# A change to a kernel

A Trainium2 kernel in Tile. Each change is traced through the code before it is run; then its result is given, and at the end why.

## The inputs

From the reference program:

~~~python
D_MODEL = 1024
BATCH = 1
SEQ = 512
DEPTH = 2
N_MIXERS = 3
MEM_LEN = 256
DA_HEADS = 8
DA_HEAD_DIM = 64
DA_QBLOCK = 128
ROPE_THETA = 10000.0
POOL_WINDOWS = (2, 4, 8, 16)
POOL_GROUPS = len(POOL_WINDOWS)
POOL_GROUP_DIM = D_MODEL // POOL_GROUPS
RET_HEADS = 4
RET_QK_DIM = D_MODEL // RET_HEADS
RET_V_DIM = 2 * RET_QK_DIM
RET_CHUNK = 128
XA_HEADS = 4
XA_HEAD_DIM = D_MODEL // XA_HEADS
D_FF = 2816
DEEPNORM_ALPHA = (2 * DEPTH) ** 0.25
DEEPNORM_BETA = (8 * DEPTH) ** -0.25
LN_EPS = 1e-5
N_DA = len(range(0, DEPTH, N_MIXERS))
N_POOL = len(range(1, DEPTH, N_MIXERS))
N_RET = len(range(2, DEPTH, N_MIXERS))
kernel_name = "hybrid_diffattn_pool_retention_deepnorm"
_drawn_inputs = setup_inputs
def setup_inputs(seed: int = 0) -> dict:
    key = jax.random.key(seed)
    ks = jax.random.split(key, 24)
    f32 = jnp.float32
    D, F = D_MODEL, D_FF
    nrm = lambda k, shape, std: jax.random.normal(k, shape, f32) * std
    x = nrm(ks[0], (BATCH, SEQ, D), 1.0)
    mem = nrm(ks[1], (BATCH, MEM_LEN, D), 1.0)
    offset = jax.random.randint(ks[2], (BATCH, 1), 0, 4096, dtype=jnp.int32)
    positions = (jnp.arange(SEQ, dtype=jnp.int32)[None, :] + offset).astype(jnp.int32)
    ffn_w_in = nrm(ks[3], (DEPTH, 2, D, 2 * F), D ** -0.5)
    ffn_w_out = nrm(ks[4], (DEPTH, 2, F, D), F ** -0.5 * DEEPNORM_BETA)
    ln_g = 1.0 + nrm(ks[5], (DEPTH, 4, D), 0.02)
    ln_b = nrm(ks[6], (DEPTH, 4, D), 0.02)
    da_w_qkv = nrm(ks[7], (N_DA, D, 3 * DA_HEADS * 2 * DA_HEAD_DIM), D ** -0.5)
    da_w_o = nrm(ks[8], (N_DA, DA_HEADS * 2 * DA_HEAD_DIM, D),
                 (DA_HEADS * 2 * DA_HEAD_DIM) ** -0.5 * DEEPNORM_BETA)
    da_lam_q = nrm(ks[9], (N_DA, 2, DA_HEAD_DIM), 0.1)
    da_lam_k = nrm(ks[10], (N_DA, 2, DA_HEAD_DIM), 0.1)
    da_subln_g = 1.0 + nrm(ks[11], (N_DA, 2 * DA_HEAD_DIM), 0.02)
    pool_w = nrm(ks[12], (N_POOL, POOL_GROUPS, POOL_GROUP_DIM, POOL_GROUP_DIM),
                 POOL_GROUP_DIM ** -0.5 * DEEPNORM_BETA)
    pool_b = nrm(ks[13], (N_POOL, POOL_GROUPS, POOL_GROUP_DIM), 0.02)
    pool_scale = 1.0 + nrm(ks[14], (N_POOL, D), 0.02)
    ret_w_qkvg = nrm(ks[15], (N_RET, D, 2 * RET_HEADS * RET_QK_DIM + 2 * RET_HEADS * RET_V_DIM),
                     D ** -0.5)
    ret_w_o = nrm(ks[16], (N_RET, RET_HEADS * RET_V_DIM, D),
                  (RET_HEADS * RET_V_DIM) ** -0.5 * DEEPNORM_BETA)
    xa_wq = nrm(ks[17], (DEPTH, D, D), D ** -0.5)
    xa_wkv = nrm(ks[18], (DEPTH, D, 2 * D), D ** -0.5)
    xa_wo = nrm(ks[19], (DEPTH, D, D), D ** -0.5 * DEEPNORM_BETA)
    return {"x": x, "mem": mem, "positions": positions,
            "ffn_w_in": ffn_w_in, "ffn_w_out": ffn_w_out, "ln_g": ln_g, "ln_b": ln_b,
            "da_w_qkv": da_w_qkv, "da_w_o": da_w_o, "da_lam_q": da_lam_q,
            "da_lam_k": da_lam_k, "da_subln_g": da_subln_g,
            "pool_w": pool_w, "pool_b": pool_b, "pool_scale": pool_scale,
            "ret_w_qkvg": ret_w_qkvg, "ret_w_o": ret_w_o,
            "xa_wq": xa_wq, "xa_wkv": xa_wkv, "xa_wo": xa_wo}
def setup_inputs(seed=0):
    import zlib
    import numpy as np
    out = dict(_drawn_inputs(seed))
    spreads = {}
    factors = {'da_lam_q': 8.0, 'da_subln_g': 23.537, 'pool_b': 4.029, 'pool_scale': 25.197}
    for name, (base, spread) in spreads.items():
        noise = np.random.default_rng([zlib.crc32(name.encode()), seed]).standard_normal(out[name].shape)
        drawn = base * np.exp(spread * noise) if base else spread * noise
        out[name] = __import__('jax').numpy.asarray(drawn.astype(out[name].dtype))
    for name, factor in factors.items():
        out[name] = (out[name] * factor).astype(out[name].dtype)
    return out
~~~

## The kernel

This version passes the check below. Parts that the changes do not touch are left out, as marked.

~~~python
import math
from contextlib import ExitStack, contextmanager, nullcontext
import numpy as np
import concourse.bass as bass
import concourse.tile as tile
from concourse import mybir
F32 = mybir.dt.float32
F32R = mybir.dt.float32r
I32 = mybir.dt.int32
AF = mybir.ActivationFunctionType
ALU = mybir.AluOpType
AX = mybir.AxisListType
PSUM = bass.MemoryType.PSUM
P = 128
D = 1024
S = 512
NT = S // P
KC = D // P
DFF = 2816
# ... lines 20 to 25 left out
DA_DK = 64
XA_H = 4
# ... lines 28 to 30 left out
BAND = P + 16
V_FIRST, LEAD, GAP = 6, 6000, 900
W_SC, W_T, W_O, W_E = (1.1, 1.4, 1.8, 2.2), (0.5, 0.7, 0.9, 1.1), (0.4, 0.8, 0.6, 1.1), (0.6, 0.8)
LT, LO, LS = 2, 3, 4
HALVES = (slice(0, DA_DK), slice(DA_DK, P))
# ... lines 36 to 41 stand in the diff
INV_FREQ_BITS = (
    0x3F800000, 0x3F3FF911, 0x3F0FF59A, 0x3ED7E89B, 0x3EA1E89B, 0x3E72D423, 0x3E361887, 0x3E088D77,
    0x3DCCCCCD, 0x3D99940D, 0x3D6655C2, 0x3D2CBA15, 0x3D0186E3, 0x3CC2434F, 0x3C91AD39, 0x3C5A7BF2,
    0x3C23D70A, 0x3BF5B9B0, 0x3BB8449C, 0x3B8A2E77, 0x3B4F3E38, 0x3B1B690D, 0x3AE91528, 0x3AAEC98E,
    0x3A83126F, 0x3A44948C, 0x3A136A16, 0x39DD1725, 0x39A5CB60, 0x3978A815, 0x393A7753, 0x390BD472,
)
def _two_pi_pieces():
    two_pi = 2.0 * math.pi
    pieces, rest = [], two_pi
    for bits in (11, 11, 11):
# ... lines 52 to 54 left out
        pieces.append(c)
        rest -= c
    pieces.append(rest)
    return pieces
def shape_constants():
# ... lines 60 to 62 left out
    quarter, half, e = (p // 32) % 2, (p // 16) % 2, p % 16
# ... lines 64 to 67 left out
    for g, w in enumerate(WINDOWS):
# ... lines 69 to 75 left out
def drain(units):
    for _ in units:
        pass
def few(units, n):
    for _ in range(n):
        next(units, None)
class Trunk:
# ... lines 83 to 89 stand in the diff
            self.nc.vector.tensor_sub(lo, src, hi.bitcast(F32)),
        )
    def split_scaled(self, hi, lo, src, scale):
        self.nc.scalar.activation(hi, src, AF.Copy, scale=scale)
        self.nc.vector.scalar_tensor_tensor(
            lo, src, scale, hi.bitcast(F32), ALU.mult, ALU.subtract
        )
    def act(self, tag, shape=(P, S), dtype=F32R):
        return self.phase[tag].tile(list(shape), dtype, tag=tag, name=tag, bufs=self.bufs[tag])
    def pair(self, tag, shape=(P, S)):
        return self.act(tag, shape), self.act(tag, shape)
    def pool(self, name, **k):
        return self.tc.tile_pool(name=name, bufs=1, reuse_waits="tile", **k)
    def pad(self, ctx, nbytes):
        if nbytes:
            pool = ctx.enter_context(self.pool("pad"))
# ... lines 106 to 111 left out
    def phase_pool(self, gain, spare, **bufs):
        self.gain, self.spare, self.bufs, self.phase = gain, spare, bufs, {}
        with ExitStack() as ctx:
            for t in bufs:
                if t == "_x":
                    self.to_x(ctx)
                else:
                    self.phase[t] = ctx.enter_context(self.pool(t))
            yield
    @contextmanager
    def stage_pools(self, w, raw, order):
        with ExitStack() as ctx:
            self.stage = {}
            for n in order:
                if n == "wh" == order[0]:
                    self.to_w(ctx)
                if n == "mem":
                    self.to_x(ctx)
                self.stage[n] = ctx.enter_context(self.pool(n))
            self.banks = {n: ctx.enter_context(self.pool(n, space=PSUM)) for n in ("px", "py", "yz")}
            self.w_bufs, self.raw_bufs, self.aux_turn = w, raw, 0
            yield
    def raw_tile(self, shape, tag="raw"):
        return self.stage[tag].tile([P] + list(shape), F32, tag=tag, name=tag, bufs=self.raw_bufs[tag])
    def mm(self, name):
        return self.mmp.tile([P, S], F32, tag="mm", name=name)
    def aux(self, name, tag=None):
        if tag is None:
            tag = list(self.banks)[self.aux_turn % 3]
            self.aux_turn += 1
        return self.banks[tag].tile([P, S], F32, tag=tag, name=name, bufs=2)
    def small(self, tag, shape=(P, 2)):
        return self.smallp.tile(list(shape), F32, tag=tag, name=tag)
    def tmp(self, tag, shape=(P, S)):
        return self.act(tag, shape, F32)
    def mm3(self, out, w, x, start, stop, again=False):
        mm = self.nc.tensor.matmul
        mm(out, w[0], x[0], start=start, stop=False, skip_group_check=again)
        mm(out, w[0], x[1], start=False, stop=False, skip_group_check=again)
        self.last_mm = mm(out, w[1], x[0], start=False, stop=stop, skip_group_check=again)
        return 3 * max(107, out.shape[-1] * 0.42)
# ... lines 153 to 158 stand in the diff
                credit -= gap * weight
                weight = next(side, WAIT)
                if weight is WAIT:
                    credit, weight = 0, 1.0
                weight = weight or 1.0
        self.clock = float("inf")
        drain(side)
    def raw(self, shape, src):
        t = self.raw_tile(shape)
        self.nc.sync.dma_start(t, src)
        return t
    def raw_cols(self, w, c0, width=256):
        raw = self.raw_tile((8, 256))
        self.last_load = self.nc.sync.dma_start(
            raw[:, :, :width], w[:, c0 : c0 + width].rearrange("(k p) n -> p k n", p=P)
        )
        return raw
    def split_weights(self, hi, lo, src):
        if not self.gates:
            return self.split(hi, lo, src)
        gate = self.gates.pop(0)
        act, dve = self.turned if gate == NT and not self.late else self.ends[min(gate, NT - 1)]
        with self.tc.issue_after(act.ins):
            self.nc.scalar.copy(hi, src)
        with self.tc.issue_after(dve.ins):
            self.nc.vector.tensor_sub(lo, src, hi.bitcast(F32))
    def hl(self, shape):
        return (
            self.stage["wh"].tile(shape, F32R, tag="wh", name="wh", bufs=self.w_bufs),
            self.stage["wl"].tile(shape, F32R, tag="wl", name="wl", bufs=self.w_bufs),
        )
    def cols(self, raw, j):
# ... lines 191 to 196 stand in the diff
            c = c0 + j * P
            self.nc.sync.dma_start(raw[:, j], w[:, c : c + P].rearrange("(k p) n -> p k n", p=P))
        return raw
    def cols_rope(self, raw, j, wait=False):
        nc = self.nc
        w = self.hl([P, 8, P])
        src = raw[:, j].rearrange("p k (m h q e) -> p (k m) q h e", m=2, h=2, q=2)
        hi, lo = (t.rearrange("p k (m q h e) -> p (k m) q h e", m=2, q=2, h=2) for t in w)
        nc.scalar.copy(hi, src)
        with self.tc.issue_after(self.turned[1].ins) if wait else nullcontext():
            for q in range(2):
                self.last_low = nc.vector.tensor_sub(
                    lo[:, :, q], src[:, :, q], hi[:, :, q].bitcast(F32)
                )
# ... lines 211 to 233 stand in the diff
                t = self.hl([P, 2, S])
                self.split_weights(t[0], t[1], raw[:, j : j + 2])
                got += [(t[0][:, i], t[1][:, i]) for i in range(2)]
        return got
    def xs(self, k, t0=0, t1=S):
        h, j = divmod(k, 4)
        return self.xh[h][:, j, t0:t1], self.xl[h][:, j, t0:t1]
    def project(self, out, w, parts=((0, S),)):
        for t0, t1 in parts:
            for k in range(KC):
                yield self.mm3(
                    out[:, t0:t1],
                    (w[0][:, k], w[1][:, k]),
                    self.xs(k, t0, t1),
                    start=k == 0,
                    stop=k == KC - 1,
                )
    def load_gains(self, layer, i):
        got = [self.tmp(tag, (P, D)) for tag in self.gain]
        for t, n in zip(got, ("ln_g", "ln_b")):
            self.nc.sync.dma_start(t, self.a[n][layer, i][None].to_broadcast([P, D]))
# ... lines 255 to 258 left out
        self.ln_next_gb = None
        self.ends = []
        self.ln_next = ("pool" if layer else "da", "xa", "ffn", "ffn")[i]
# ... lines 262 to 269 left out
    def ln_add(self, t, half, scale, ps):
        X = self.X[t][:, half * S : (half + 1) * S]
# ... lines 272 to 274 left out
    def ln_token(self, t):
        nc, X = self.nc, self.X[t]
# ... lines 277 to 280 left out
        if self.last_ln:
            cols = [slice(half * S, (half + 1) * S) for half in range(2)]
        else:
            cols = [slice(0, D)]
# ... lines 285 to 288 left out
        nc.scalar.activation(var, var, AF.Copy, scale=1.0 / D, bias=EPS * self.ln_scale**2)
# ... lines 290 to 302 left out
    def last_summed(self, c0, ps):
        nc, X, n = self.nc, self.X[NT - 1], ps.shape[-1]
# ... lines 305 to 311 left out
        nc.vector.scalar_tensor_tensor(x, x, 1.0, ps, ALU.mult, ALU.add, accum_out=e["s"][:, k : k + 1])
# ... lines 313 to 330 left out
        halves = [slice(half * S, (half + 1) * S) for half in range(2)]
# ... lines 332 to 342 left out
        for y, c in zip(self.end_y, halves):
            nc.vector.scalar_tensor_tensor(X[:, c], y, e["var"], b[:, c], ALU.mult, ALU.add)
            nc.sync.dma_start(self.out[(NT - 1) * P :, c], X[:, c])
    def summed(self, half, t, scale, ps):
        self.ln_add(t, half, scale, ps)
        if self.late and (half, t) in TURNS:
            self.turn_late(len(self.late) - 1)
        if half:
            self.ln_token(t)
    def turn_late(self, wait=0):
        while self.late[wait:]:
            t = self.late.pop(0)
            for half in range(2):
                self.turn(t, half)
    def new_xt(self):
        self.xh = [self.xtp.tile([P, 4, S], F32R, tag="xh", name="xh") for _ in range(2)]
        self.xl = [self.xtp.tile([P, 4, S], F32R, tag="xl", name="xl") for _ in range(2)]
        self.factors = self.factor_views()
    def turn(self, t, half, tag="px"):
        pt = self.aux("pt", tag if "ra" in self.stage else None).rearrange("p (c n) -> p c n", c=4)
        c0 = half * S
# ... lines 364 to 370 stand in the diff
        self.turned = self.split(hi[:, :, o], lo[:, :, o], pt)
    def queue_behind(self, ins, first):
        info = mybir.DependencyInfo(mybir.DependencyClass.NoSync, mybir.DependencyReason.DATA)
        self.tc.add_manual_dep(ins.ins, first.ins.name, info, reason="queue_behind")
    def behind(self):
        return self.tc.issue_after(self.last_mm.ins)
    @contextmanager
    def after(self, group):
        with ExitStack() as ctx:
            for i in group:
                ctx.enter_context(self.tc.issue_after(i.ins))
            yield
    def transpose4(self, pt, blocks):
        for j, b in enumerate(blocks):
            self.nc.tensor.transpose(pt[:, j], b, self.ident)
    def to_tokens(self, parts, w, k0, kn, first, last, scale, homes=(None, None)):
        nc = self.nc
        ws = [None, None]
        for half, t in LAST if last else sorted(LAST):
            c, o = slice(half * S, (half + 1) * S), slice(t * P, (t + 1) * P)
# ... lines 391 to 398 left out
            else:
                X = self.X[t][:, c]
# ... lines 401 to 403 left out
    def ffn(self, layer, j, ln, beside=()):
        w_in, w_out = self.a["ffn_w_in"][layer, j], self.a["ffn_w_out"][layer, j]
        self.seven_of, self.factors = {}, self.factor_tiles()
# ... lines 407 to 409 left out
        def start(turn):
            ups = FFN_TURNS[turn][0]
            early = (2, 1, 1) if turn == 0 else (0, 0)
            rest = self.load_rest.pop if turn == 0 and at_start else lambda: lambda: None
            got = [self.up(w_in, u, lane, early[lane], rest() if lane == 0 else None) for lane, u in enumerate(ups)]
# ... lines 415 to 421 left out
        works = start(0)
# ... lines 423 to 432 left out
        self.late = []
# ... lines 434 to 438 left out
        second = self.second_factors()
# ... lines 440 to 447 left out
        for turn in range(n):
            behind = turn == n - 1
# ... lines 450 to 469 left out
            works = coming
        drain(works[0])
    def factor_views(self):
        views = [t.rearrange("p a (b n) -> p (a b) n", n=2 * P) for t in self.xh + self.xl]
        got = [v[:, i : i + 4] for v in views for i in (0, 4)]
        return list(zip(got[:4], got[4:]))
    def factor_tiles(self):
        new = lambda: [self.act("xe", (P, 4, 2 * P)) for _ in range(3)]
        return self.factor_views() + list(zip(new(), new()))
    def second_factors(self):
        nc, F, H = self.nc, self.factors, 2 * P
        s1, a21, a11, a12 = (self.tmp("hb", (P, 4, H)) for i in range(4))
        s2 = self.tmp("sr", (P, 4, H))
# ... lines 483 to 488 left out
        def part(i, x, o=slice(0, H)):
            self.split(F[i][0][:, :, o], F[i][1][:, :, o], x)
        for t in (2, 3):
            o = slice(t % 2 * P, (t % 2 + 1) * P)
            pts = []
            for half in range(2):
                pt = self.aux("pt", (("py", "yz"), ("px", "py"))[t % 2][half])
# ... lines 496 to 508 left out
        s4 = s1
# ... lines 510 to 513 left out
        s3 = a21
# ... lines 515 to 518 left out
        nc, H = self.nc, 2 * P
        def source(row, col):
            c0 = (col - 1) * DFF + u * H
            return w[(row - 1) * S : row * S, c0 : c0 + H].rearrange("(k p) n -> p k n", p=P)
        def load(tag, *block):
            t = self.raw_tile((4, H), tag)
            self.last_load = nc.sync.dma_start(t, source(*block))
            return t
        def more(t, *block):
            nc.gpsimd.dma_start(t, source(*block), accum_op=ALU.add)
        def operand(raw):
            v = self.hl([P, 4, H])
            splits.append(self.split(v[0], v[1], raw))
            return v
        def product(ps, v, a, start=False):
            x = self.factors[a]
            if between and start and a == 0:
                for parts in (((0, 0), (0, 1)), ((1, 0),)):
                    for n in range(8):
                        j, k = divmod(n, 4)
                        for i, l in parts:
                            self.last_mm = nc.tensor.matmul(
                                ps[:, j], v[i][:, k, j * P : (j + 1) * P], x[l][:, k],
                                start=n == i == l == 0, stop=n == 7 and i == 1, skip_group_check=True,
                            )
                return
            for j in range(2):
                o = slice(j * P, (j + 1) * P)
                for k in range(4):
                    self.mm3(
                        ps[:, j], (v[0][:, k, o], v[1][:, k, o]), (x[0][:, k], x[1][:, k]),
                        start and j == k == 0, j == 1 and k == 3, True,
                    )
        bank = lambda t: t.rearrange("p (j n) -> p j n", j=2)
# ... lines 553 to 555 left out
        yz = "py" if third else "yz"
        ra = load("ra", 1, 1)
        if between:
            between()
        rc = load("rc", 2, 1)
# ... lines 561 to 572 left out
        p1 = sp()
# ... lines 574 to 585 left out
        rd = load("rc", 2, 2)
        p5 = sp()
# ... lines 588 to 594 left out
        u2 = sp()
# ... lines 596 to 616 left out
        nc, H = self.nc, 2 * P
        a11, a12, a21, a22 = hr[:, 0, :H], hr[:, 1, :H], hr[:, 0, H:], hr[:, 1, H:]
# ... lines 619 to 621 left out
        s1, s2, s3, s4 = (sr[:, i] for i in range(4))
# ... lines 623 to 631 left out
        r0 = pairs[0] * 2 * P
        rows = w[r0 : r0 + 4 * P].rearrange("(k c p) n -> p c k n", c=2, p=P)
        def load(i, c, half):
            t = self.tmp(f"b{i}", (P, 2, S))
            nc.sync.dma_start(t, rows[:, c - 1, :, (half - 1) * S : half * S])
            return t
# ... lines 638 to 640 left out
        def operand(raw):
            t = self.hl([P, 2, S])
            self.split(t[0], t[1], raw)
            return [(t[0][:, i], t[1][:, i]) for i in range(2)]
        def more(t, x):
            nc.vector.tensor_tensor(t, t, x, ALU.add)
        def product(ps, b, a, ws, start=False):
            o = slice(b * P, (b + 1) * P)
            for k in range(2):
                h, l = hs[k][a]
                self.mm3(ps, (h[:, o], l[:, o]), ws[k], start and k == 0, k == 1, not start)
# ... lines 652 to 659 left out
        ws = operand(b11)
# ... lines 661 to 667 left out
        ws = operand(b21)
# ... lines 669 to 673 left out
        ws = operand(b11)
# ... lines 675 to 682 left out
        ws = operand(b22)
# ... lines 684 to 687 left out
        ws = operand(b11)
# ... lines 689 to 693 left out
        ws = operand(b12)
# ... lines 695 to 698 left out
        ws = operand(b11)
# ... lines 700 to 703 left out
    def plain_down(self, w, layer, j, ln, beside):
        tiles = [[self.raw_tile((2, S), t) for t in ("ra", "ra", "rc")]]
        tiles.append([self.tmp(t, (P, 2, S)) for t in ("b4", "b3", "b2")])
        for half in range(2):
            for t, u in zip(tiles[half], FFN_LAST):
                src = w[u * 2 * P : (u + 1) * 2 * P, half * S : (half + 1) * S]
                self.nc.sync.dma_start(t, src.rearrange("(c p) n -> p c n", p=P))
        yield
        ws = [[], []]
        def operand(half, k):
            t = tiles[half][k]
            if half == 0:
                v = self.hl([P, 2, S])
            elif k < 2:
                v = self.pair("hb", (P, 2, S))
            else:
                v = [[self.act("ha") for c in range(2)] for _ in range(2)]
                for c in range(2):
                    self.split(v[0][c], v[1][c], t[:, c])
                ws[half].append(v)
                return
            self.split(v[0], v[1], t)
            ws[half].append([[x[:, c] for c in range(2)] for x in v])
        def product(ps, half, t, k, n=slice(0, S)):
            o = slice(t * P, (t + 1) * P)
            for c in range(2):
                h = [x[:, c, o] for x in self.seven_of[FFN_LAST[k]]]
                self.mm3(ps, h, [x[c][:, n] for x in ws[half][k]], k == c == 0, k == 2 and c == 1)
# ... lines 732 to 734 left out
        for n, (half, t) in enumerate(LAST):
# ... lines 736 to 770 left out
        drain(beside)
    def rope_tables(self):
# ... lines 773 to 813 left out
        nc.scalar.activation(Sn, r, AF.Sin, scale=self.rope[:, 1:2])
        V.scalar_tensor_tensor(k, r, -1.0, r, ALU.mult, ALU.max)
        yield
        V.tensor_scalar(k, k, -1.0, float(np.float32(math.pi / 2)), ALU.mult, ALU.add)
        nc.scalar.activation(r, k, AF.Sin)
        yield
    def lam(self):
        nc = self.nc
        lq = self.tmp("p", (P, 2, DA_DK))
        lk = self.tmp("p", (P, 2, DA_DK))
        nc.sync.dma_start(lq, self.a["da_lam_q"][0][None].to_broadcast([P, 2, DA_DK]))
        nc.sync.dma_start(lk, self.a["da_lam_k"][0][None].to_broadcast([P, 2, DA_DK]))
        nc.vector.tensor_tensor(lq, lq, lk, ALU.mult)
        d = self.ropep.tile([P, 2], F32, name="lam_d")
        nc.vector.tensor_reduce(d, lq, AX.X, ALU.add)
        nc.scalar.activation(d, d, AF.Exp)
        n = self.ropep.tile([P, 1], F32, name="nlam")
        nc.vector.tensor_sub(n, d[:, 0:1], d[:, 1:2])
        nc.vector.tensor_scalar(n, n, LAM_INIT, -1.0, ALU.add, ALU.mult)
# ... lines 833 to 839 stand in the diff
                o = (t + i) * P
                for k in range(KC):
                    yield self.mm3(ps[:, i], self.xs(k, o, o + P), ws[k], k == 0, k == KC - 1)
            self.turn_late()
            v = self.act("v", (P, 2, 2, 2, P))
            ps = ps.rearrange("p t (h n) -> p t h n", h=2)
            self.split(v[:, :, :, 0], v[:, :, :, 1], ps)
            vs += [v[:, i] for i in range(2)]
    def da_rope(self, ps):
        nc = self.nc
        t1, t2 = self.tmp("rt"), self.tmp("rt")
        nc.vector.stream_shuffle(t2, ps, [(i + 16) % 32 for i in range(32)])
        nc.vector.tensor_tensor(t1, ps, self.ropeC, ALU.mult)
        nc.gpsimd.tensor_tensor(t2, t2, self.ropeS, ALU.mult)
        nc.vector.tensor_tensor(t1, t1, t2, ALU.add)
        return t1
    def da_query(self, ps):
        nc, t = self.nc, self.da_rope(ps)
        got = [self.act("qk") for m in range(2)]
        scale = DA_DK**-0.5
        for m, q in enumerate(got):
# ... lines 861 to 866 left out
    def da_key(self, ps):
        nc, t = self.nc, self.da_rope(ps)
        his, los = [self.act("qk") for m in range(2)], self.low_keys[len(self.heads) % 2]
        for m in range(2):
            here, there = HALVES[m], HALVES[1 - m]
            hi, lo = his[m], los[m]
# ... lines 873 to 876 left out
    def da_scores(self, st, i):
        nc = self.nc
        q, k, n = st["q"], st["k"], (i + 1) * P
        qi, kn = slice(i * P, n), slice(0, n)
        mx, rc, cf = self.small("mx"), self.small("rc", (P, 1)), self.small("cf", (P, 1))
        sm = st["sm"][:, i]
        sc = [self.aux("sc")[:, :n] for m in range(2)]
        mm = nc.tensor.matmul
# ... lines 885 to 898 left out
    def da_turn(self, st, i):
        pt = self.aux("pt").rearrange("p (c n) -> p c n", c=NT)
# ... lines 901 to 905 left out
    def da_out(self, st, i):
# ... lines 907 to 911 left out
        a, o, po, mm = st.pop(("a", i)), st["o"], st["po"], nc.tensor.matmul
# ... lines 913 to 938 left out
    def da_turn_out(self, st):
        pt, o = self.aux("pt"), st.pop("o")
        self.transpose4(pt.rearrange("p (c n) -> p c n", c=NT), [o[:, i] for i in range(NT)])
        hi, lo = self.pair("oT")
        self.split_scaled(hi, lo, pt, self.subg)
        return hi, lo
    def da_main(self):
        w, w_o = self.a["da_w_qkv"][0], self.a["da_w_o"][0]
        self.turn_late(1)
        for n in range(0, DA_H, 2):
# ... lines 949 to 951 left out
            rq, rk = self.raw_heads(w, n * P), self.raw_heads(w, D + n * P)
            for h in range(n, n + 2):
                q = self.mm("q")
                ws = self.cols_rope(rq, h % 2, h == 0)
# ... lines 956 to 958 left out
                ws = self.cols_rope(rk, h % 2, h == 0)
# ... lines 960 to 996 left out
    def diff_attention(self, layer, ln):
        self.low_keys = [self.pair("low") for i in range(2)]
        for pair in self.low_keys:
            for m, t in enumerate(pair):
                self.nc.gpsimd.memset(t[HALVES[1 - m]].bitcast(F32), 0.0)
        self.heads, self.oT = [], [None] * DA_H
        self.weave(self.da_main(), self.da_side(), GAP)
        self.begin_ln(layer, ln, 1.0)
        home = lambda tag: lambda: self.pair(tag)
        homes = [[home("qk")] * 4, [home("low"), home("low"), home("p"), home("p")]]
        drain(self.to_tokens(self.oT[4:], self.a["da_w_o"][0], 4, 4, False, True, ALPHA, homes))
# ... lines 1008 to 1021 left out
        self.pool_w = self.tmp("pw", (P, KC, 256))
        nc.sync.dma_start(self.pool_w, w.rearrange("(k p) n -> p k n", p=P))
        rows, self.pool_rows = self.a["pool_b"].rearrange("l g c -> l (g c)"), []
        for half in range(2):
# ... lines 1026 to 1032 left out
        for half, (sc, bs) in enumerate(self.pool_rows):
# ... lines 1034 to 1043 left out
    def pool_mixer(self, layer, ln):
# ... lines 1045 to 1055 left out
        mm = nc.tensor.matmul
        yield
        for c in range(KC):
            if c == 2:
                with self.tc.issue_after(split[1].ins):
                    self.pool_weights()
            g = c // 2
            half, o = c // 4, slice((c % 4) * P, (c % 4 + 1) * P)
            pp = self.aux("pp")
            with self.behind():
                for t in range(NT):
                    xh, xl = (x[:, o] for x in xs[half][t])
                    n = BAND if t < NT - 1 else P
                    out = pp[:, t * P : t * P + n]
                    m = (bandf if t == 0 else bandh)[:, g, :n]
                    mm(out, xh, m, start=t == 0, stop=False, skip_group_check=True)
                    if t == 0:
                        m0 = bandl[:, g]
                        mm(out[:, :16], xh, m0, start=False, stop=False, skip_group_check=True)
                    mm(out, xl, m, start=False, stop=t == NT - 1, skip_group_check=True)
            q = self.pair("pooled")
# ... lines 1077 to 1083 stand in the diff
            for half in range(2):
                ps = self.aux("ps")
                for j in range(2):
                    g = half * 2 + j
                    for k in range(2):
                        q = pooled[2 * g + k]
                        self.mm3(
                            ps[:, j * 256 : (j + 1) * 256],
                            (q[0][:, o], q[1][:, o]),
                            wg[2 * g + k],
                            k == 0,
                            k == 1,
# ... lines 1096 to 1102 stand in the diff
        src = self.a["mem"][0].rearrange("(m p) (h d) -> p m h d", p=P, h=2)
        if tag:
            raw = [[self.tmp(tag) for h in range(2)] for m in range(2)]
            for m in range(2):
                for h in range(2):
                    nc.sync.dma_start(raw[m][h], src[:, m, h])
        else:
            t = self.xtp.tile([P, 2, 2, S], F32, tag="xh", name="memraw")
            nc.sync.dma_start(t, src)
            raw = [[t[:, m, h] for h in range(2)] for m in range(2)]
        self.memT = []
        for c in range(0, KC, 2):
            pt = self.aux("pt") if tag else self.aux("pt", "px") if c % 4 else self.mm("pt")
            pt = pt.rearrange("p (c m n) -> p c m n", c=2, m=2)
            with nullcontext() if tag else self.tc.issue_after(self.amid.ins):
                for i in range(2):
                    for m in range(2):
                        o = (c + i) % 4 * P
                        self.nc.tensor.transpose(
                            pt[:, i, m], raw[m][c // 4][:, o : o + P], self.ident
                        )
            t = tuple(self.stage["mem"].tile([P, 2, MEM], F32R, name=f"mem{c}{n}") for n in "hl")
            self.split(t[0], t[1], pt.rearrange("p c m n -> p c (m n)"))
            self.memT += [(t[0][:, i], t[1][:, i]) for i in range(2)]
# ... lines 1127 to 1148 stand in the diff
        return tuple(
# ... lines 1150 to 1162 stand in the diff
    def xa_head(self, qs, kt, v):
        nc = self.nc
        pT = [self.pair("pT") for _ in range(2)]
        ps = []
        for tt in range(0, NT, 2):
            sc = self.aux("xs").rearrange("p (t n) -> p t n", t=2)
            for i in range(2):
                o = slice((tt + i) * P, (tt + i + 1) * P)
                for c in range(2):
                    q = qs[c]
                    self.mm3(
                        sc[:, i], (q[0][:, o], q[1][:, o]), (kt[0][:, c], kt[1][:, c]), c == 0, c == 1
                    )
            mx, sm, rc = self.small("mx"), self.small("sm"), self.small("rx")
            nc.vector.tensor_reduce(mx, sc, AX.X, ALU.max, negate=True)
            p = self.tmp("p", (P, 2, MEM))
# ... lines 1179 to 1182 left out
            nc.vector.reciprocal(rc, sm)
            for i in range(2):
                nc.vector.tensor_scalar(p[:, i], p[:, i], rc[:, i : i + 1], None, ALU.mult)
            ps.append(p)
            yield
        for tt in range(0, NT, 2):
            p = ps[tt // 2]
            pt = self.aux("pt").rearrange("p (m i n) -> p m i n", m=2, i=2)
            for m in range(2):
                for i in range(2):
                    nc.tensor.transpose(pt[:, m, i], p[:, i, m * P : (m + 1) * P], self.ident)
            for m in range(2):
                o = slice(tt * P, (tt + 2) * P)
                self.split(pT[m][0][:, o], pT[m][1][:, o], pt[:, m].rearrange("p i n -> p (i n)"))
            yield
        for c in range(2):
            e = slice(c * P, (c + 1) * P)
# ... lines 1200 to 1213 stand in the diff
        for h in range(heads):
# ... lines 1215 to 1270 stand in the diff
        with ExitStack() as ctx:
            pool = lambda name, bufs, **k: ctx.enter_context(tc.tile_pool(name=name, bufs=bufs, **k))
            self.constp = pool("const", 1)
            self.tokp = pool("tok", 1)
            self.smallp = pool("small", 4)
            self.pad(ctx, (LINE - 160) % ROUND)
            self.xtp = pool("xt", 2)
            self.mmp = pool("mm", 2, space=PSUM)
            c = lambda shape, name, dt=F32: self.constp.tile(shape, dt, name=name)
            self.X = [self.tokp.tile([P, D], F32, name=f"X{t}") for t in range(NT)]
            def load_x(t, c=slice(0, D)):
                nc.sync.dma_start(self.X[t][:, c], a["x"][0, t * P : (t + 1) * P, c])
            self.ident = c([P, P], "ident")
            nc.sync.dma_start(self.ident, a["ident"])
            load_half = lambda half: [load_x(t, slice(half * S, (half + 1) * S)) for t in range(2)]
            load_half(0)
            self.load_rest = [lambda: (load_x(2), load_x(3)), lambda: load_half(1)]
            self.mhalf = c([P, NT], "mhalf")
# ... lines 1289 to 1297 left out
        self.side.append(self.pool(name, side="right"))
# ... lines 1299 to 1302 left out
        return self.stage_pools(4, dict(ra=4, rc=3), ("wh", "wl", "ra", "rc"))
    def other_pools(self, order=("wh", "wl", "raw")):
        return self.stage_pools(5, dict(raw=2), order)
    def ffn_phase(self, **more):
        bufs = dict(b1=1, b3=1, b2=1, b4=1, _x=0, xe=6, hb=4, sp=4, ha=4, sr=1, hr=3)
        return self.phase_pool(("hr", "sr"), "sp", **bufs, **more)
    def ffn_first(self, layer, ln):
        with self.ffn_pools():
            if layer == 0:
                self.ropep = self.side_pool("rope")
                with self.ffn_phase():
                    self.ffn(layer, 0, ln, self.da_constants())
            else:
                self.layerp = self.side_pool("pool")
                with self.ffn_phase():
                    self.ffn(layer, 0, ln)
    def ffn_second(self, layer, ln):
        with self.ffn_pools(), self.ffn_phase():
            self.ffn(layer, 1, ln)
    def mixer(self, layer, ln):
        if layer == 0:
            bufs = dict(low=4, rt=2, a=4, p=4, o=1, qk=8, _x=0, v=4, oT=11)
            with self.other_pools(), self.phase_pool(("v", "v"), "rt", **bufs):
                self.diff_attention(layer, ln)
# ... lines 1327 to 1333 stand in the diff
            with self.phase_pool(("gb", "gb"), "sq", **bufs):
                side = self.pool_mixer(layer, ln)
# ... lines 1336 to 1342 stand in the diff
            self.close_side()
    def da_constants(self):
        nc, a = self.nc, self.a
        c = lambda shape, name, dt=F32: self.ropep.tile(shape, dt, name=name)
        self.rope = c([P, 2], "rope")
# ... lines 1348 to 1351 left out
        with self.tc.issue_after(self.last_load.ins):
# ... lines 1353 to 1358 left out
        nc.vector.tensor_scalar(self.subg, self.subg, 1.0 - LAM_INIT, None, ALU.mult)
        yield from self.rope_tables()
_INS = [
    "x", "mem", "positions", "ffn_w_in", "ffn_w_out", "ln_g", "ln_b", "da_w_qkv", "da_w_o",
    "da_lam_q", "da_lam_k", "da_subln_g", "pool_w", "pool_b", "pool_scale",
# ... lines 1364 to 1383 left out
~~~

## The check

Each version is built for the chip and then run in the instruction-level simulator with its race detector on. The run must end, and the outputs must be finite and agree with the reference within bounds. A version can fail by a data race, a semaphore race, a deadlock, NaN or inf, wrong values, a read of memory that it has not written, or a refusal by the build. The simulator fills memory that was never written with NaN and refuses most reads of bytes that still belong to an earlier tile. Tile gives a tile its slot at its first write; tiles of one tag take their slots in the order in which the code first writes them, while other ready work may be reordered; a deadlock over slots is found when the kernel is built.

## Change 1, to the kernel above

~~~diff
--- before.py
+++ after.py
@@ -36,6 +36,7 @@
 FFN_TURNS = (((0, 1, 2), ()), ((3, 4), (0, 1)), ((5, 6), (2, 3)), ((7, 8), (4, 5)), ((9, 10), (6, 7)))
 FFN_LAST = (8, 9, 10)
 GATES = {"xa": (1, 2)}
+XA_ORDER = ("qq1q1qq1q1qQ" "r22r2r2rr3rrR333", "qsqsrsqs2qqqqQ" "2r33rrr3rrR3")
 LAST = ((0, 0), (0, 1), (1, 0), (1, 1), (0, 2), (1, 2), (0, 3), (1, 3))
 TURNS = ((1, 2), (0, 3))
 APART, ROUND, LINE = 64, 512, 480
@@ -83,7 +84,7 @@
     def __init__(self, tc, a, out, upto=8):
         self.tc, self.nc, self.a, self.out, self.upto = tc, tc.nc, a, out, upto
         self.side, self.late, self.gates = [], [], []
-        self.ln_next_gb, self.kv_bufs = None, 8
+        self.ln_next_gb, self.kv_bufs, self.raw_rows = None, 8, 4
     def split(self, hi, lo, src):
         return (
             self.nc.scalar.copy(hi, src),
@@ -153,6 +154,7 @@
     def weave(self, main, side, gap, lead=0):
         self.clock, credit, weight = 0, -lead, 1.0
         for ns in main:
+            ns = ns or 0
             self.clock += ns
             credit += ns
             while credit >= gap * weight:
@@ -191,6 +193,15 @@
         w = self.hl([P, 8, P])
         self.split_weights(w[0], w[1], raw[:, :, j * P : (j + 1) * P])
         return w
+    def raw_quarter(self, w, r0, c0, width):
+        raw = self.raw_tile((4 * 256 // width, width))
+        rows = w[r0 : r0 + P * 4 * 256 // width, c0 : c0 + width]
+        self.last_load = self.nc.sync.dma_start(raw, rows.rearrange("(k p) n -> p k n", p=P))
+        return raw
+    def raw_keys(self, w, h):
+        return [self.raw_quarter(w, 0, h * 256 + j * P, P) for j in range(2)]
+    def raw_values(self, w, h):
+        return [self.raw_quarter(w, r, D + h * 256, 256) for r in (0, S)]
     def raw_heads(self, w, c0):
         raw = self.raw_tile((2, KC, P))
         for j in range(2):
@@ -211,23 +222,22 @@
         return w
     def wide(self, raw):
         got = []
-        for j in range(0, 8, 4):
+        for half in raw:
             t = self.hl([P, 4, 256])
-            self.split_weights(t[0], t[1], raw[:, j : j + 4])
+            self.split_weights(t[0], t[1], half)
             got += [(t[0][:, i], t[1][:, i]) for i in range(4)]
         return got
     def rows(self, w, k0, kn, c0, homes=None):
-        got = []
-        for k in range(0, kn, 4):
-            n = min(4, kn - k)
-            raw = self.raw_tile((4, S))
+        got, n = [], self.raw_rows
+        for k in range(0, kn, n):
+            raw = self.raw_tile((n, S))
             r0 = (k0 + k) * P
             self.nc.sync.dma_start(
-                raw[:, :n], w[r0 : r0 + n * P, c0 : c0 + S].rearrange("(k p) n -> p k n", p=P)
+                raw, w[r0 : r0 + n * P, c0 : c0 + S].rearrange("(k p) n -> p k n", p=P)
             )
             if homes:
-                got += [home() for home in homes]
-                for j, t in enumerate(got):
+                got += [home() for home in homes[k : k + n]]
+                for j, t in enumerate(got[k:]):
                     self.split(t[0], t[1], raw[:, j])
                 continue
             for j in range(0, n, 2):
@@ -364,7 +374,7 @@
         with self.behind() if self.last_mm else nullcontext():
             self.transpose4(pt, [self.X[t][:, c0 + j * P : c0 + (j + 1) * P] for j in range(4)])
         o = slice(t * P, (t + 1) * P)
-        if self.ln_next == "ffn":
+        if self.ln_next != "da":
             hi, lo = self.factors[half]
         else:
             hi, lo = self.xh[half], self.xl[half]
@@ -833,7 +843,7 @@
         return n
     def da_values(self, h, vs):
         raw = self.raw_cols(self.a["da_w_qkv"][0], 2 * D + h * P)
-        ws = self.wide(raw)
+        ws = self.wide([raw[:, :4], raw[:, 4:]])
         for t in range(0, NT, 2):
             ps = self.mm("v").rearrange("p (t n) -> p t n", t=2)
             for i in range(2):
@@ -1077,7 +1087,7 @@
             split = self.split(q[0], q[1], pp)
             pooled.append(q)
             yield
-        wg = self.wide(self.pool_w)
+        wg = self.wide([self.pool_w[:, :4], self.pool_w[:, 4:]])
         self.begin_ln(layer, ln, 1.0)
         for t in range(NT):
             o = slice(t * P, (t + 1) * P)
@@ -1096,7 +1106,8 @@
                         )
                 self.ln_add(t, half, ALPHA, ps)
                 yield
-            self.turn_late()
+            if t < NT - 1:
+                self.turn_late()
             self.ln_token(t)
     def load_memory(self, tag=None):
         nc = self.nc
@@ -1127,22 +1138,29 @@
         if tag and LINE < 480:
             self.stage["mem"].tile([P, (480 - LINE) // 4], F32, name="mempad")
     def xa_kv(self, w, h):
-        kt = self.keys.pop(0) if self.keys else (yield from self.xa_k(w, h))
-        return kt, (yield from self.xa_v(w, h))
-    def xa_k(self, w, h, raw=None, then=None):
-        rk = raw or self.raw_cols(w, h * 256)
+        kt = self.keys.pop(0) if self.keys else None
+        if not kt:
+            kt = yield from self.xa_k(w, h)
+            yield None
+        self.kv.append((kt, (yield from self.xa_v(w, h))))
+    def xa_k(self, w, h, raw=None, then=None, turn=None):
+        rk = raw or self.raw_keys(w, h)
         ps = self.mm("pk").rearrange("p (c n) -> p c n", c=2)
         for j in range(2):
+            wk = self.hl([P, KC, P])
             with self.after(self.x_split if raw and not then else ()):
-                wk = self.cols(rk, j)
+                self.split_weights(wk[0], wk[1], rk[j])
             if then and j == 1:
                 then()
             for k in range(KC):
                 yield self.mm3(
                     ps[:, j], (wk[0][:, k], wk[1][:, k]), self.memT[k], k == 0, k == KC - 1
                 )
+            if j == 0:
+                yield None
         kt = self.kv_tiles((P, 2, MEM))
-        self.turn_late()
+        if turn:
+            drain(turn)
         self.split(kt[0], kt[1], ps)
         return kt
     def kv_tiles(self, shape):
@@ -1150,13 +1168,15 @@
             self.kvp.tile(list(shape), F32R, tag="kv", name="kv", bufs=self.kv_bufs) for _ in range(2)
         )
     def xa_v(self, w, h, raw=None):
-        wv = self.wide(raw or self.raw_cols(w, D + h * 256))
+        wv = self.wide(raw or self.raw_values(w, h))
         ps = self.mm("pv").rearrange("p (m n) -> p m n", m=2)
         for m in range(2):
             o = slice(m * P, (m + 1) * P)
             for k in range(KC):
                 mt = self.memT[k]
                 yield self.mm3(ps[:, m], (mt[0][:, o], mt[1][:, o]), wv[k], k == 0, k == KC - 1)
+            if m == 0:
+                yield None
         v = self.kv_tiles((P, 2, MEM))
         self.split(v[0], v[1], ps)
         return v
@@ -1200,14 +1220,15 @@
             po = self.aux("xo")
             for m in range(2):
                 self.mm3(po, (v[0][:, m, e], v[1][:, m, e]), pT[m], m == 0, m == 1)
-            o = self.pair("oT")
-            self.split(o[0], o[1], po)
-            self.oT.append(o)
+            if c == 0:
+                o = self.pair("oT" if len(self.oT) < 4 else "xe", (P, 2, S))
+            self.split(o[0][:, c], o[1][:, c], po)
+            self.oT.append((o[0][:, c], o[1][:, c]))
             yield
     def early_kv(self, layer, ln, heads, raws):
         w, keys = self.a["xa_wkv"][layer], {}
         def load_more():
-            keys[1] = self.raw_cols(w, 256)
+            keys[1] = self.raw_keys(w, 1)
             with self.tc.issue_after(self.last_load.ins):
                 self.pool_loads()
                 self.ln_next_gb = self.load_gains(layer, ln)
@@ -1215,56 +1236,167 @@
             kt = yield from self.xa_k(w, h, keys.get(h, raws[0]), load_more if h == 0 else None)
             self.kv.append((kt, (yield from self.xa_v(w, h, raws[1] if h == 0 else None))))
         self.keys.append((yield from self.xa_k(w, heads)))
+    def xa_factors(self):
+        nc, F, H = self.nc, self.factors, 2 * P
+        a11, a12, a21, s1 = (self.tmp("oT", (P, 4, H)) for i in range(4))
+        for r, (hi, lo) in zip((a11, a12), F):
+            nc.gpsimd.tensor_tensor(r, hi.bitcast(F32), lo.bitcast(F32), ALU.add)
+        def part(i, x, o=slice(0, H)):
+            self.split(F[i][0][:, :, o], F[i][1][:, :, o], x)
+        for t in (2, 3):
+            o = slice(t % 2 * P, (t % 2 + 1) * P)
+            pts = []
+            for half in range(2):
+                pt = self.aux("pt", ("py", "yz")[half]).rearrange("p (c n) -> p c n", c=4)
+                c0 = half * S
+                with self.behind():
+                    self.transpose4(pt, [self.X[t][:, c0 + j * P : c0 + (j + 1) * P] for j in range(4)])
+                pts.append(pt)
+            nc.scalar.copy(a21[:, :, o], pts[0])
+            nc.vector.tensor_tensor(s1[:, :, o], pts[1], a21[:, :, o], ALU.subtract)
+            part(3, s1[:, :, o], o)
+            part(2, pts[1], o)
+            yield
+        s2, s4, s3 = s1, a12, a21
+        nc.vector.scalar_tensor_tensor(s2, s1, -1.0, a11, ALU.mult, ALU.subtract)
+        nc.vector.scalar_tensor_tensor(s4, s2, -1.0, a12, ALU.mult, ALU.subtract)
+        part(6, s4)
+        yield
+        part(4, s2)
+        nc.vector.tensor_tensor(s3, a11, a21, ALU.subtract)
+        part(5, s3)
+        yield
+    def xa_queries(self, w, h, q):
+        nc, H = self.nc, 2 * P
+        def source(row, col):
+            c0 = (h + col - 1) * H
+            return w[(row - 1) * S : row * S, c0 : c0 + H].rearrange("(k p) n -> p k n", p=P)
+        def load(*block):
+            t = self.raw_tile((4, H))
+            nc.sync.dma_start(t, source(*block))
+            return t
+        def more(t, *block):
+            nc.gpsimd.dma_start(t, source(*block), accum_op=ALU.add)
+        def operand(raw):
+            v = self.hl([P, 4, H])
+            self.split_weights(v[0], v[1], raw)
+            return v
+        def product(ps, v, a, start=False):
+            x = self.factors[a]
+            for j in range(2):
+                o = slice(j * P, (j + 1) * P)
+                for k in range(4):
+                    yield self.mm3(
+                        ps[:, j], (v[0][:, k, o], v[1][:, k, o]), (x[0][:, k], x[1][:, k]),
+                        start and j == k == 0, j == 1 and k == 3, True,
+                    )
+        bank = lambda t: t.rearrange("p (j n) -> p j n", j=2)
+        halves = slice(0, H), slice(H, S)
+        scale = (D // XA_H) ** -0.5
+        def done(i, half, src, by):
+            hi, lo = (t[:, :, halves[half]] for t in q[i])
+            self.split_scaled(hi, lo, src, by)
+        def home(i, half):
+            return q[i][1][:, :, halves[half]].bitcast(F32)
+        ra, rc = load(1, 1), load(2, 1)
+        x = bank(self.aux("x", "px"))
+        v = operand(ra)
+        more(ra, 1, 2)
+        yield from product(x, v, 0, True)
+        p1 = self.tmp("p", (P, 2, H))
+        nc.scalar.copy(p1, x)
+        yield None
+        y = bank(self.aux("y", "yz"))
+        v = operand(rc)
+        rd = load(2, 2)
+        yield from product(y, v, 1, True)
+        nc.vector.tensor_tensor(p1, y, p1, ALU.add)
+        q[0] = self.pair("q", (P, 2, S))
+        done(0, 0, p1, scale)
+        yield None
+        z = bank(self.aux("z", "yz"))
+        v = operand(ra)
+        more(ra, 2, 2)
+        yield from product(z, v, 3, True)
+        q[1] = self.pair("q", (P, 2, S))
+        p5 = home(1, 1)
+        nc.scalar.copy(p5, z)
+        yield None
+        v = operand(rd)
+        more(rd, 1, 2)
+        yield from product(z, v, 6)
+        yield None
+        v = operand(ra)
+        more(ra, 2, 1)
+        yield from product(x, v, 4)
+        u2 = home(1, 0)
+        nc.scalar.copy(u2, x)
+        nc.vector.tensor_tensor(u2, z, u2, ALU.add)
+        done(1, 0, u2, -scale)
+        yield None
+        yield from product(x, operand(rd), 5)
+        nc.vector.tensor_tensor(p5, x, p5, ALU.add)
+        done(1, 1, p5, -scale)
+        yield None
+        yield from product(x, operand(ra), 2)
+        done(0, 1, x, scale)
+        yield None
+    def part(self, units):
+        for ns in units:
+            if ns is None:
+                return
+            yield ns
     def xa_main(self, layer):
         wq, wkv = self.a["xa_wq"][layer], self.a["xa_wkv"][layer]
-        early = len(self.kv)
-        for h in range(XA_H):
-            if h >= len(self.kv):
-                self.kv.append((yield from self.xa_kv(wkv, h)))
-            kt, v = self.kv[h]
-            raw = self.raw_cols(wq, h * 256)
-            qs = []
-            ws = [self.cols(raw, c) for c in range(2)]
-            ps = [self.mm("xq") for c in range(2)]
-            for p in ((0, 2 * P), (2 * P, S)) if self.late else ((0, S),):
-                for c in range(2):
-                    yield from self.project(ps[c], ws[c], (p,))
-                    self.turn_late(1 - c)
-            for c in range(2):
-                q = self.pair("q")
-                self.split_scaled(q[0], q[1], ps[c], (D // XA_H) ** -0.5)
-                qs.append(q)
-            self.heads.append((self.clock, (qs, kt, v)))
-            if 0 < early and h + early < XA_H:
-                self.kv.append((yield from self.xa_kv(wkv, h + early)))
+        self.late, second = [], self.xa_factors()
+        if layer == 0:
+            kt = yield from self.xa_k(wkv, 0, turn=(next(second) for t in range(2)))
+            self.kv.append((kt, (yield from self.xa_v(wkv, 0))))
+            drain(second)
+        qs = [[None] * 2 for n in range(2)]
+        works = {n: self.xa_queries(wq, 2 * i, qs[i]) for i, n in enumerate("qr")}
+        works.update((str(h), self.xa_kv(wkv, h)) for h in range(XA_H))
+        for n in XA_ORDER[layer]:
+            if n == "s":
+                next(second)
+            elif n in "QR":
+                i = "QR".index(n)
+                for j in range(2):
+                    q = [(qs[i][j][0][:, c], qs[i][j][1][:, c]) for c in range(2)]
+                    self.heads.append((self.clock, 2 * i + j, q))
+            else:
+                yield from self.part(works[n])
         yield from self.to_tokens(self.oT, self.a["xa_wo"][layer], 0, 4, True, False, ALPHA)
     def xa_side(self):
         for h in range(XA_H):
             while h >= len(self.heads) or self.clock < self.heads[h][0] + 3000:
                 yield WAIT
-            yield from self.xa_head(*self.heads[h][1])
+            yield from self.xa_head(self.heads[h][2], *self.kv[h])
     def cross_attention(self, layer, ln):
-        bufs = dict(q=8, oT=10, gb=2)
+        bufs = dict(xe=6, q=4, oT=4)
+        self.raw_rows = 2
         if layer == 0:
             self.kv, self.keys = [], []
             mem = self.side_pool("mem")
-            with self.other_pools():
+            with self.stage_pools(4, dict(raw=5), ("wh", "wl", "raw")):
                 self.stage["mem"] = mem
-                with self.phase_pool(("gb", "gb"), "p", pT=6, p=4, kv=8, _x=0, **bufs):
+                with self.phase_pool(("xe", "xe"), "p", pT=4, p=4, kv=8, _x=0, **bufs):
                     self.kvp = self.phase["kv"]
                     with self.tc.high_priority():
                         self.load_memory("p")
                     self.xa(layer, ln)
             self.close_side()
         else:
-            with self.later, self.phase_pool(("gb", "gb"), "p", _x=0, pT=6, p=4, **bufs):
+            with self.later, self.phase_pool(("xe", "xe"), "p", _x=0, pT=4, p=4, **bufs):
                 self.xa(layer, ln)
     def xa(self, layer, ln):
-        self.heads, self.oT = [], []
-        self.weave(self.xa_main(layer), self.xa_side(), 2500)
+        self.heads, self.oT, self.factors = [], [], self.factor_tiles()
+        self.weave(self.xa_main(layer), self.xa_side(), 2100)
         self.begin_ln(layer, ln, 1.0)
         kv = lambda: self.kv_tiles((P, S))
-        homes = [[lambda: self.pair("q")] * 4, [kv] * 4]
+        wide = [self.pair("q", (P, 2, S)) for k in range(2)]
+        views = [tuple(t[:, i] for t in pair) for pair in wide for i in range(2)]
+        homes = [[lambda v=v: v for v in views], [kv] * 4]
         drain(self.to_tokens(self.oT[4:], self.a["xa_wo"][layer], 4, 4, False, True, ALPHA, homes))
     def run(self):
         tc, nc, a = self.tc, self.nc, self.a
@@ -1327,7 +1459,7 @@
             self.close_side()
         else:
             self.later = ExitStack()
-            self.later.enter_context(self.other_pools(("wh", "wl", "mem", "raw")))
+            self.later.enter_context(self.stage_pools(4, dict(raw=4), ("wh", "wl", "mem", "raw")))
             self.to_w(self.later)
             self.kvp = self.later.enter_context(self.pool("kv"))
             bufs = dict(pw=1, ps=4, gb=2, _x=0, pooled=16, sq=1)
@@ -1336,7 +1468,7 @@
                 with self.tc.high_priority():
                     self.load_memory()
                 w = self.a["xa_wkv"][layer]
-                raws = [self.raw_cols(w, c) for c in (0, D)]
+                raws = [self.raw_keys(w, 0), self.raw_values(w, 0)]
                 next(side)
                 self.kv, self.keys, self.kv_bufs = [], [], 10
                 self.weave(self.early_kv(layer, ln, 2, raws), side, 850, 8500)
~~~

### Trace

1. The diff, hunk by hunk.
- `XA_ORDER` is a new string per layer. `raw_rows` starts at 4. `weave` maps None to 0.
- `raw_quarter`, `raw_keys` and `raw_values` are new: 4 KiB tiles of tag `raw`, two per call.
- `wide` takes two halves. `rows` loads `raw_rows` rows per tile.
- `turn` writes `self.factors[half]` unless `ln_next` is "da".
- `da_values` and `pool_mixer` slice into halves. The pool mixer skips `turn_late` at t=3.
- `xa_kv`, `xa_k` and `xa_v` yield None between parts and append to `self.kv`.
- `xa_head` writes wide `oT` or `xe` pairs.
- `xa_factors` and `xa_queries` are a seven-product scheme over tags `oT`, `xe`, `p`, `q`, `raw`, `wh`, `wl` and banks `px`, `py`, `yz`.
- Pools: layer 0 has w=4, raw=5; layer 1 has w=4, raw=4. The phase has xe=6, q=4, oT=4, pT=4, p=4.

2. Is the algebra right? Let a11, a12 be the low-token halves and a21, a22 the high ones.
- `s1`=a22-a21, `s2`=a21-a22-a11, `s4`=a11+a22-a21-a12, `s3`=a11-a21.
- x = w11·a11 and y = w21·a12, so p1 is q1 low.
- z = (w11+w12)s1, copied to p5, then z += w22·s4. x += (w11+w12+w22)s2. The sum x+z is -(w12·a11+w22·a12), and `-scale` repairs the sign.
- x += (w22+w12)s3, and x+p5 = -(w12·a21+w22·a22).
- x += (w11+w12+w22+w21)a22 leaves w11·a21+w21·a22.
All four blocks come out right. The in-place `split_scaled` on `home` reads and writes the same elements.

3. Do the accumulation flags hold? The Trainium skill's PSUM page says that a `first_mm` clears the bits of a whole bank in the quadrants written. `start and j == k == 0` fires once per bank. Later products into x and z carry start False, so the bits stay set and the adds happen. The `ps[:, 1]` columns find clear bits and overwrite. This closes.

4. Do the part counts match? `xa_queries` has 7 None yields. Layer 0 has seven `q`, seven `r`, four each of `1`, `2`, `3`. A full `xa_kv` takes four parts (j==0, after keys, m==0, end). Layer 1 has four `s` for four yields, seven `q`, seven `r`, two `2` (key ready from `early_kv`) and four `3`. Counts agree.

5. Is `self.kv[3]` present when head 3 is taken? In layer 1 one part follows `R`, about 8·322=2580 ns, below the 3000 wait. In layer 0 three parts follow, about 7700, while head 2 must first run its six units at 2100. It is present.

6. Are factors 0 and 1 complete and inside 256 columns? In the pool mixer, t=1 turns token tile 0, t=2 turns 1, and t=3 is skipped, taking the late list to hold each finished tile (the appending line is left out). `self.late = []` then drops 2 and 3, which `xa_factors` transposes itself. The writes stay below column 256.

7. Do tags `oT`, `xe` and `q` come free? Four `oT` scratch tiles end with `xa_factors`, then two head pairs take them. Six `xe` factor tiles end at part 6 of `r`; heads 2 and 3 take four and the gains two. The `q` tiles of `r` wait on scores of heads 0 and 1, which need nothing from `r`. In layer 1 `r` part 1 makes both `px` banks live, but the factors name only `py` and `yz`, and no head exists before `Q`. These close.

8. Does tag `raw` suffice in layer 0, with five slots? Through "qq1": `q` holds `ra` and `rd` (`rc` is last read in part 2), and `raw_keys` takes two. Four of five. Through "r22": `ra`, `rc` and two keys, four. It suffices.

9. Does it suffice in layer 1, with four slots from `self.stage_pools(4, dict(raw=4), ...)`? The order begins "qsqsrsqs2qqqqQ".
- q1: `ra, rc = load(1, 1), load(2, 1)`: two live.
- q2: `v = operand(rc)` ends `rc`; `rd = load(2, 2)`. Live: ra, rd.
- r1: its own `ra`, `rc` are loaded. Live: q.ra, q.rd, r.ra, r.rc, that is four of four.
- q3: `operand(ra)` and `more(ra, 2, 2)`. Nothing is released, since ra is read again in parts 5 and 7.
- `2`: the key is popped, and `xa_v` runs `wv = self.wide(raw or self.raw_values(w, h))`, which asks for two more `raw` tiles.

10. Which read could release a slot for the first value tile?
- q.rd: last read by `operand(rd)` in q6.
- q.ra: `operand(ra)` in q7.
- r.rc: `operand(rc)` in r2, after `Q`.
- r.ra: r7.
Every one is traced after `2`, so the question is whether the scheduler may run one early.

11. Each of those reads is a split whose output is a new tile: `v = self.hl([P, 4, H])`, tags `wh` and `wl`. In `2`, `wide` also writes `self.hl([P, 4, 256])` from the value tiles, earlier in the code than q4, q5, q6, q7 and r2. Tiles of one tag are first written in code order. So the `wh` tile of q4 and all later ones follow the value `wh` tile. That tile needs the value DMA, the DMA needs a `raw` slot, and the slot needs q6, q7, r2 or r7, each needing a later `wh` tile. The cycle is closed.

12. Could an earlier release break it? The `early_kv` raws are not counted among the four, so they give no spare. `w_bufs` of 4 does not matter, as the order and not the number of `wh` slots binds. Taking `self.keys` as empty changes nothing: `raw_keys` asks for two `raw` tiles as well. The loads of `r` are both issued in its first part, with no yield between.

13. Remaining places. `rows` with n=2 indexes `homes[k : k + n]` and `got[k:]` consistently. `raw_rows` staying 2 touches only later `to_tokens` calls that use these 4 KiB tiles. Gpsimd operands of the new adds are in SBUF and the accumulating DMAs are on gpsimd, where the skill's DMA page puts them.

14. Weighing: algebra, flags and part counts hold. The slot cycle in layer 1's cross attention arises on every schedule, because four live `raw` tiles meet a fifth request ahead of the splits that would release them. The forecast is a deadlock over slots, found when the kernel is built.

Verdict before the run: it deadlocks (chance of passing: 12 in 100).

### Result

The version deadlocked.

~~~text
DeadlockException: Deadlock detected!
Tile raw_16670 (needed by I-16671, InstDMACopy from kernel.py::199) is waiting for a slot of tag 'raw' (without tag= or offset=, a tile's tag is its name) of pool 'raw' (bufs=4); all of that tag's slots are held by raw_16482, raw_16545, raw_16592, raw_16594.
If the tiles on a line above must be live at the same time, raise bufs= for their tag or give some of them another tag.
  line 1512, in kernel: with tile.TileContext(nc) as tc:
~~~

## Trying a fix

Steps 9 to 11 found it: `raw_16670` is likely the first value tile; `raw_16482`, `raw_16545`, `raw_16592` and `raw_16594` fill bufs=4. The repair can ask for values while two slots are free; swapping `2` and `r` in layer 1's order does that without more SBUF.

~~~diff
--- before.py
+++ after.py
@@ -37,5 +37,5 @@
 FFN_LAST = (8, 9, 10)
 GATES = {"xa": (1, 2)}
-XA_ORDER = ("qq1q1qq1q1qQ" "r22r2r2rr3rrR333", "qsqsrsqs2qqqqQ" "2r33rrr3rrR3")
+XA_ORDER = ("qq1q1qq1q1qQ" "r22r2r2rr3rrR333", "qsqs2sqsrqqqqQ" "2r33rrr3rrR3")
 LAST = ((0, 0), (0, 1), (1, 0), (1, 1), (0, 2), (1, 2), (0, 3), (1, 3))
 TURNS = ((1, 2), (0, 3))
~~~

At `2` only `ra` and `rd` of `q` are live, so the two value tiles make four and `wide` releases them. `r` then makes four again, and q6 and q7 release two without a new tile. Keys and values of `3` also reach four. Part counts and everything after `Q` stay equal. The value weights hold two of four `wh` slots for longer, leaving two to rotate. A later fault, in `kv` or a bank, may have been hidden. Chance of passing: 72 in 100.

The patched version was refused by the build.

~~~text
DOES NOT COMPILE: [INTERNAL_ERROR] [NCC_INLA001] Unhandled exception with message: === BIR verification failed ===
Reason: Instruction output is consumed by FP32r matmult I-7622 but is not rounded to FP32r
Instruction: I-7087
Opcode: TensorCopy
Instruction Source: (TensorCopy: I-7087)Source Kernel "kernel:"File "kernel.py",line 1323
Output index: 0
Argument AP:
Access Pattern: [[1024,128],[512,2],[1,256]]
Offset: 256
Memory Location: {q_7086}@SB<0,187360>(128x4096)#Internal DebugInfo: <q_7086||[128, 2, 512]>
[cut]
~~~

### A second try, on top of the first

The slot deadlock is gone: the version now reaches BIR verification, which refuses a write that the deadlock hid. The message, cut after its frames, blames I-7087, output offset 256 in `q_7086`, shape [128, 2, 512]. That is the second token half, so `p5 = home(1, 1)` followed by `nc.scalar.copy(p5, z)`. `home` bitcasts an F32R `q` tile to F32, so the copy leaves unrounded bits in a tile that score matmul I-7622 reads. The later `split_scaled` overwrites them, but the verifier judges this write too. `u2 = home(1, 0)` makes the same slip. Rounding the partial sums would cost accuracy; a repair needs F32 scratch outside `q`. Tag `p` already holds `p1` at this size, and its head tiles are released after their transposes.

~~~diff
--- before.py
+++ after.py
@@ -1297,6 +1297,4 @@
             hi, lo = (t[:, :, halves[half]] for t in q[i])
             self.split_scaled(hi, lo, src, by)
-        def home(i, half):
-            return q[i][1][:, :, halves[half]].bitcast(F32)
         ra, rc = load(1, 1), load(2, 1)
         x = bank(self.aux("x", "px"))
@@ -1320,5 +1318,5 @@
         yield from product(z, v, 3, True)
         q[1] = self.pair("q", (P, 2, S))
-        p5 = home(1, 1)
+        p5 = self.tmp("p", (P, 2, H))
         nc.scalar.copy(p5, z)
         yield None
@@ -1330,5 +1328,5 @@
         more(ra, 2, 1)
         yield from product(x, v, 4)
-        u2 = home(1, 0)
+        u2 = self.tmp("p", (P, 2, H))
         nc.scalar.copy(u2, x)
         nc.vector.tensor_tensor(u2, z, u2, ALU.add)
~~~

Only rounded outputs of `split_scaled` now enter `q`, and no pool grows. The risk is tag `p` with four slots: in `r`, `p1` waits for a `q` slot from head 0, `p5` and `u2` for one from head 1. The woven order puts head 0's two tiles before `p5`, and head 1 fits beside `p5` and `u2`, so no cycle appears. A later numerical or scheduling fault may still be hidden. Chance of passing: 73 in 100.

The patched version passed the check.

The run confirms both patches together; the patched version was not run on a chip. It cures the fault for the check: partial sums no longer enter `q`. It gives up their home in `q` for `p` slots. `u2` was mended beside `p5` and is unproven alone. "Only rounded outputs of `split_scaled`" omits `xa`'s weights, written by `split`; "without a new tile" means no `raw` tile, since `operand` writes `wh` and `wl`.

## Why change 1 failed

The first fault is a cycle of slots. By the stated rule, tiles of one tag are first written in code order, so a split that would free a `raw` slot cannot run ahead of an earlier request's split into `wh` and `wl`. Before the change `xa_main` loaded one query tile per head and split all of it at once, so no query load stayed unread while keys or values were asked for.

The second fault was in the change from the start, hidden because ordering stopped first. The build's message gives the rule for a TensorCopy: an output that an FP32r matmul consumes must be rounded to FP32r. A plain copy through a bitcast to F32 breaks it, and the refusal came although `split_scaled` overwrites those elements before the scores read them. Before the change the query tiles were written by `split_scaled` alone, through F32R views, so nothing unrounded was stored there.

On a chip. The build stops while the instructions are being ordered, so no program exists and nothing reaches a chip.

The trace in hindsight. Steps 9 and 11 decided the deadlock. No step found the second fault: step 2 saw that `split_scaled` works in place on `home`, but judged only the elements and not the dtype of the earlier write.

Step 1 is loose in two places that decide nothing: `raw_quarter` makes one tile per call, and of `xa_kv`, `xa_k` and `xa_v` only `xa_kv` appends to `self.kv`. Step 6 rested on a left-out line, as it said. The patched version passed, which agrees with the algebra and flags of steps 2 and 3 and with the `oT` and `xe` slots of step 7; the low tile of `q[1]` in `xa_queries` is now first written in part 5 and no longer in part 3, and `p` carries the scratch. Step 5 was exercised even by the failing version: the weaving runs as the code is traced, and the message comes from the `with tile.TileContext(nc) as tc:` line, where scheduling is done on exit, so every `self.kv[h]` had been found. The layer 0 string is unchanged in the patched version, which agrees with step 8's count.

To carry over. When generators that share a slotted tag are interleaved by an order string, count the tiles still awaiting a read at each letter. Then check whether the reads that free them write tiles of another tag that come later in code order than those of the new request. When a tile that a matmul reads as F32R is borrowed as F32 scratch, check every write into it, even one that is overwritten later.
